# A change to a kernel

A Trainium2 kernel in raw Bass for eight cores. Each change is traced through the code before it is run; then its result is given, and at the end why.

## The reference

~~~python
import math
import jax, jax.numpy as jnp
from jax import lax
import numpy as np
D_MODEL = 1024
BATCH = 4
SEQ = 8192
DEPTH = 1
ATTN_HEADS = 8
HEAD_DIM = 64
ATTN_QK_WIDTH = ATTN_HEADS * 2 * HEAD_DIM
ATTN_V_WIDTH = ATTN_HEADS * 2 * HEAD_DIM
ATTN_WIDTH = ATTN_V_WIDTH
CONV_WIDTH = D_MODEL
CONV_K = 3
N_BRANCHES = 2
NUM_BUCKETS = 32
MAX_DISTANCE = 128
Q_BLOCK = 128
DEEPNORM_ALPHA = (2.0 * DEPTH) ** 0.25
DEEPNORM_BETA = (8.0 * DEPTH) ** -0.25
LN_EPS = 1e-5
RMS_EPS = 1e-5
NEG_INF = -1e30
IN_WIDTHS = [ATTN_QK_WIDTH, ATTN_QK_WIDTH, ATTN_V_WIDTH, ATTN_WIDTH,
             CONV_WIDTH, CONV_WIDTH, CONV_WIDTH, CONV_WIDTH]
IN_SPLITS = [int(s) for s in np.cumsum(IN_WIDTHS)[:-1]]
IN_TOTAL = int(sum(IN_WIDTHS))
kernel_name = "hybrid_diffattn_shortconv_gated_merge"
def layer_norm(x, gain=None, bias=None):
    xf = x.astype(jnp.float32)
    mu = jnp.mean(xf, axis=-1, keepdims=True)
    var = jnp.mean(jnp.square(xf - mu), axis=-1, keepdims=True)
    y = (xf - mu) * lax.rsqrt(var + LN_EPS)
    if gain is not None:
        y = y * gain.astype(jnp.float32) + bias.astype(jnp.float32)
    return y.astype(x.dtype)
def t5_bucket(rel):
    n = jnp.maximum(-rel, 0)
    max_exact = NUM_BUCKETS // 2
    is_small = n < max_exact
    nf = jnp.maximum(n, 1).astype(jnp.float32)
    large = max_exact + (jnp.log(nf / max_exact) / math.log(MAX_DISTANCE / max_exact)
                         * (NUM_BUCKETS - max_exact)).astype(jnp.int32)
    large = jnp.minimum(large, NUM_BUCKETS - 1)
    return jnp.where(is_small, n, large)
def diff_attention(q, k, v, lam, rel_bias):
    b_, s_, _ = q.shape
    nb = s_ // Q_BLOCK
    q = q * (HEAD_DIM ** -0.5)
    q = q.reshape(b_, nb, Q_BLOCK, ATTN_HEADS, 2, HEAD_DIM).transpose(1, 0, 3, 4, 2, 5)
    k = k.reshape(b_, s_, ATTN_HEADS, 2, HEAD_DIM).transpose(0, 2, 3, 1, 4)
    v = v.reshape(b_, s_, ATTN_HEADS, 2 * HEAD_DIM).transpose(0, 2, 1, 3)
    qpos = jnp.arange(s_, dtype=jnp.int32).reshape(nb, Q_BLOCK)
    kpos = jnp.arange(s_, dtype=jnp.int32)
    def block(args):
        q_blk, qp = args
        rel = kpos[None, :] - qp[:, None]
        bias = rel_bias[t5_bucket(rel)].astype(jnp.float32).transpose(2, 0, 1)
        s = jnp.einsum('bhiqd,bhikd->bhiqk', q_blk, k).astype(jnp.float32)
        s = s + bias[None, :, None]
        s = jnp.where((rel <= 0)[None, None, None], s, NEG_INF)
        p = jax.nn.softmax(s, axis=-1)
        a = p[:, :, 0] - lam * p[:, :, 1]
        return jnp.einsum('bhqk,bhkd->bhqd', a.astype(v.dtype), v)
    o = lax.map(block, (q, qpos))
    return o.transpose(1, 0, 3, 2, 4).reshape(b_, s_, ATTN_HEADS, 2 * HEAD_DIM)
def short_conv(bg, cg, xin, conv_w):
    v = cg * xin
    vp = jnp.pad(v, ((0, 0), (CONV_K - 1, 0), (0, 0)))
    s_ = v.shape[1]
    conv = conv_w[0] * vp[:, 0:s_] + conv_w[1] * vp[:, 1:s_ + 1] + conv_w[2] * vp[:, 2:s_ + 2]
    return bg * conv
def hybrid_layer(x, mod, w_in, lq1, lk1, lq2, lk2, subln_gain, rel_bias, conv_w,
                 w_branch, w_gate, b_gate, w_out, ln_gain, ln_bias, lambda_init):
    shift, scale, gate = jnp.split(mod, 3, axis=-1)
    u = layer_norm(x) * (1.0 + scale[:, None]) + shift[:, None]
    proj = jnp.einsum('bsd,de->bse', u, w_in)
    q, k, v, z_a, bg, cg, xin, z_c = jnp.split(proj, IN_SPLITS, axis=-1)
    lam = (jnp.exp(jnp.sum(lq1.astype(jnp.float32) * lk1.astype(jnp.float32)))
           - jnp.exp(jnp.sum(lq2.astype(jnp.float32) * lk2.astype(jnp.float32)))
           + lambda_init)
    o = diff_attention(q, k, v, lam, rel_bias).astype(jnp.float32)
    o = o * lax.rsqrt(jnp.mean(jnp.square(o), axis=-1, keepdims=True) + RMS_EPS)
    o = (o * subln_gain.astype(jnp.float32) * (1.0 - lambda_init)).astype(x.dtype)
    y_attn = o.reshape(x.shape[0], x.shape[1], ATTN_WIDTH) * jax.nn.silu(z_a)
    y_conv = short_conv(bg, cg, xin, conv_w) * jax.nn.silu(z_c)
    g_a, g_c = jnp.split(jax.nn.sigmoid(jnp.einsum('bsd,de->bse', u, w_gate) + b_gate), 2, axis=-1)
    merged = (g_a * jnp.einsum('bse,ed->bsd', y_attn, w_branch[0])
              + g_c * jnp.einsum('bse,ed->bsd', y_conv, w_branch[1]))
    out = jnp.einsum('bsd,de->bse', merged, w_out)
    return layer_norm(DEEPNORM_ALPHA * x + (1.0 + gate[:, None]) * out, ln_gain, ln_bias)
def setup_inputs(seed: int = 0) -> dict:
    key = jax.random.key(seed)
    ks = jax.random.split(key, 24)
    f32 = jnp.float32
    d = D_MODEL
    x = jax.random.normal(ks[0], (BATCH, SEQ, d), f32)
    c = jax.random.normal(ks[1], (BATCH, d), f32)
    w_ada = jax.random.normal(ks[2], (DEPTH, d, 3 * d), f32) * (d ** -0.5) * 0.1
    b_ada = jax.random.normal(ks[3], (DEPTH, 3 * d), f32) * 0.02
    col_scale = [1.0, 1.0, DEEPNORM_BETA, 1.0, 1.0, 1.0, DEEPNORM_BETA, 1.0]
    pieces = [jax.random.normal(kk, (DEPTH, d, wdt), f32) * (d ** -0.5) * sc
              for kk, wdt, sc in zip(jax.random.split(ks[4], len(IN_WIDTHS)), IN_WIDTHS, col_scale)]
    w_in = jnp.concatenate(pieces, axis=-1)
    lambda_q1 = jax.random.normal(ks[5], (DEPTH, HEAD_DIM), f32) * 0.1
    lambda_k1 = jax.random.normal(ks[6], (DEPTH, HEAD_DIM), f32) * 0.1
    lambda_q2 = jax.random.normal(ks[7], (DEPTH, HEAD_DIM), f32) * 0.1
    lambda_k2 = jax.random.normal(ks[8], (DEPTH, HEAD_DIM), f32) * 0.1
    subln_gain = 1.0 + 0.02 * jax.random.normal(ks[9], (DEPTH, 2 * HEAD_DIM), f32)
    rel_bias = jax.random.normal(ks[10], (NUM_BUCKETS, ATTN_HEADS), f32) * 0.3
    conv_w = jax.random.normal(ks[11], (DEPTH, CONV_K, CONV_WIDTH), f32) * (CONV_K ** -0.5)
    w_branch = jax.random.normal(ks[12], (DEPTH, N_BRANCHES, ATTN_WIDTH, d), f32) * (ATTN_WIDTH ** -0.5) * DEEPNORM_BETA
    w_gate = jax.random.normal(ks[13], (DEPTH, d, N_BRANCHES * d), f32) * (d ** -0.5)
    b_gate = jax.random.normal(ks[14], (DEPTH, N_BRANCHES * d), f32) * 0.1
    w_out = jax.random.normal(ks[15], (DEPTH, d, d), f32) * (d ** -0.5) * DEEPNORM_BETA
    ln_gain = 1.0 + 0.02 * jax.random.normal(ks[16], (DEPTH, d), f32)
    ln_bias = 0.02 * jax.random.normal(ks[17], (DEPTH, d), f32)
    return {"x": x, "c": c, "w_ada": w_ada, "b_ada": b_ada, "w_in": w_in,
            "lambda_q1": lambda_q1, "lambda_k1": lambda_k1, "lambda_q2": lambda_q2, "lambda_k2": lambda_k2,
            "subln_gain": subln_gain, "rel_bias": rel_bias, "conv_w": conv_w, "w_branch": w_branch,
            "w_gate": w_gate, "b_gate": b_gate, "w_out": w_out, "ln_gain": ln_gain, "ln_bias": ln_bias}
def reference(x, c, w_ada, b_ada, w_in, lambda_q1, lambda_k1, lambda_q2, lambda_k2,
              subln_gain, rel_bias, conv_w, w_branch, w_gate, b_gate, w_out, ln_gain, ln_bias):
    h = x
    for l in range(DEPTH):
        lambda_init = 0.8 - 0.6 * math.exp(-0.3 * l)
        mod = jnp.einsum('bd,de->be', c, w_ada[l]) + b_ada[l]
        h = hybrid_layer(h, mod, w_in[l], lambda_q1[l], lambda_k1[l], lambda_q2[l], lambda_k2[l],
                         subln_gain[l], rel_bias, conv_w[l], w_branch[l], w_gate[l], b_gate[l],
                         w_out[l], ln_gain[l], ln_bias[l], lambda_init)
    return h
~~~

## The kernel

This version passes the check below. Parts that the changes do not touch are left out, as marked.

~~~python
import math
from contextlib import ExitStack
import numpy as np
import concourse.bass as bass
import concourse.mybir as mybir
from concourse.bass_utils import run_bass_kernel_spmd
F32 = mybir.dt.float32
BF16 = mybir.dt.bfloat16
ALU = mybir.AluOpType
AF = mybir.ActivationFunctionType
AX = mybir.AxisListType
D = 1024
S = 8192
# ... lines 14 to 19 left out
NT = 8
def MM(out, lhsT, rhs, start=True, stop=True):
    return lambda e: e.matmul(out(), lhsT(), rhs(), start=start, stop=stop)
# ... lines 23 to 33 left out
def TT(out, in0, in1, op):
    return lambda e: e.tensor_tensor(out(), in0(), in1(), op)
# ... lines 36 to 39 left out
def STT(out, in0, scalar, in1, op0, op1):
    return lambda e: e.scalar_tensor_tensor(out(), in0(), scalar, in1(), op0, op1)
def CP(out, in_):
    return lambda e: e.tensor_copy(out(), in_())
class Pool:
    def __init__(self, name, units, aps, fifo=True):
        self.name, self.units, self.aps, self.fifo = name, units, aps, fifo
        self.queue, self.ptr = [], 0
class VB:
    __slots__ = ("pool", "slot", "nt", "nd", "ops", "base", "i")
    def __init__(self, pool):
        self.pool, self.slot, self.nt, self.nd = pool, None, 0, 0
        self.ops, self.base = [], []
        self.i = len(pool.queue)
        pool.queue.append(self)
    def ap(self):
        return self.pool.aps[self.slot]
class Op:
    __slots__ = ("engs", "dur", "fns", "dma", "deps", "nwait", "succ", "vbs", "fresh", "prio", "seq", "kind",
                 "pair", "gate", "eng", "start", "end", "idx", "need", "sem", "val", "prev", "lat", "done", "sched",
# ... lines 60 to 68 left out
    def op(self, engs, dur, fns, reads=(), writes=(), prio=5, kind="x", nbytes=0, lat=0.0):
# ... lines 70 to 72 left out
        o.fns = fns if isinstance(fns, list) else [fns]
        o.dma = o.engs[0] == "sp"
        o.prio, o.seq, o.kind, o.nbytes, o.lat = prio, len(self.ops), kind, nbytes, lat
        o.pair, o.gate, o.succ, o.sched, o.done = None, 0.0, [], False, False
        o.need, o.sem, o.val, o.prev, o.idx = False, None, None, 0, 0
        deps, seen, fresh, vbs = [], set(), [], []
        wset = list(dict.fromkeys(writes))
        ws = set(wset)
# ... lines 81 to 111 left out
        o.deps, o.fresh, o.vbs = deps, fresh, vbs
# ... lines 113 to 124 left out
    def dma(self, out, in_, reads=(), writes=(), prio=5, nbytes=65536):
        return self.op("sp", 0.43, (lambda e: e.dma_start(out=out(), in_=in_())), reads, writes, prio, "dma", nbytes)
# ... lines 127 to 137 left out
    last = h.pop()
# ... lines 139 to 176 left out
    st = {"fi": 0, "si": 0, "pi": 0, "fil": 0.0, "mode": "x", "dma": 0.0}
# ... lines 178 to 180 left out
        if o.kind in ("F", "S", "PV"):
# ... lines 182 to 212 left out
        for vb, s_ in taken:
# ... lines 214 to 296 left out
        _, o, a = best
# ... lines 298 to 318 left out
        first = True
# ... lines 320 to 348 left out
def emit(nc, es, order):
# ... lines 350 to 391 left out
    def mk(e):
        def body(eng):
            waited = {}
            for o in by.get(e, ()):
# ... lines 396 to 404 left out
                for k, (sem, val) in w.items():
                    if waited.get(k, 0) < val:
# ... lines 407 to 415 left out
            if e == "sp":
                for i, sem in enumerate(dsems):
# ... lines 418 to 456 left out
def build_nc():
    nc = bass.Bass("TRN2", target_bir_lowering=False, dynamic_dma_scratch_size=1024)
    def din(name, shape, dt=F32):
        return nc.dram_tensor(name, list(shape), dt, kind="ExternalInput").ap()
    x_all = din("x_all", [S, D])
    x_own = din("x_own", [4096, D])
# ... lines 463 to 481 left out
    out = nc.dram_tensor("out", [4096, D], F32, kind="ExternalOutput").ap()
    def scr(name, shape, dt):
        return nc.dram_tensor(name, list(shape), dt, kind="Internal")
    kT_scr = scr("kT_scr", [8, NT, 128, 1024], BF16).ap()
    v_scr = scr("v_scr", [8, NT, 128, 8, 128], BF16).ap()
    q_scr = scr("q_scr", [NT, 8, 128, 512], BF16).ap()
    uT_scr = scr("uT_scr", [NT, 128, 8, 512], BF16).ap()
# ... lines 489 to 495 stand in the diff
        g = Graph()
        def sb(name, shape, dt=F32):
            return es.enter_context(nc.sbuf_tensor(name, list(shape), dt))
        def mkpool(name, n, shape, dt=F32, fifo=True):
            ts = [sb(f"{name}{i}", shape, dt) for i in range(n)]
            return Pool(name, [((name, i),) for i in range(n)], [t[:] for t in ts], fifo)
        PS = [es.enter_context(nc.psum_tensor(f"ps{i}", [128, 1024], F32)) for i in range(4)]
        PSB = [p.bitcast(BF16) for p in PS]
        bank = [PS[b // 2][:, (b % 2) * 512:(b % 2 + 1) * 512] for b in range(8)]
        bankb = [PSB[b // 2][:, (b % 2) * 1024:(b % 2) * 1024 + 512] for b in range(8)]
# ... lines 506 to 519 stand in the diff
        G1h = sb("G1h", [128, D])
        LGT = sb("LGT", [128, 4, 512])
        lg_rep = LGT[:, 0:2].rearrange("p a b -> p (a b)")
        lb_rep = LGT[:, 2:4].rearrange("p a b -> p (a b)")
        lv = sb("lv", [128, 4, 64])
        lsm = sb("lsm", [128, 8])
        neglam = sb("neglam", [128, 1])
        gain04 = sb("gain04", [128, 1])
# ... lines 528 to 537 left out
        PX = mkpool("X", 2, [128, D])
        PST = mkpool("ST", 2, [128, 1024])
        PXN = mkpool("XN", 8, [128, D], BF16)
        PSM = mkpool("SM", 6, [128, 16])
        UT = sb("UT", [128, 8, 2, 8, 64], BF16)
        BIG = sb("BIG", [128, 4, 8, 512], BF16)
        PBIG = Pool("BIG", [(("BIG", i, 0), ("BIG", i, 1)) for i in range(4)], [BIG[:, i] for i in range(4)])
        PUT = Pool("UT", [tuple(("UT", i) for i in range(8)), tuple(("BIG", i, o) for i in (2, 3) for o in range(2))],
                   [UT[:], BIG[:, 2:4].rearrange("p a b c -> p (a b c)").rearrange(
                       "p (k o t s) -> p k o t s", k=8, o=2, t=8)])
        PUT1 = Pool("UT", PUT.units[:1], PUT.aps[:1])
# ... lines 549 to 554 stand in the diff
        PVS = mkpool("VS", 3, [128, 512], BF16)
        PBT = sb("PBT", [128, 8, 2, 512], BF16)
        PPB = Pool("PB", [(("PB", i),) for i in range(8)], [PBT[:, i] for i in range(8)])
        QST = sb("QST", [128, 7, 2, 512], BF16)
        PQS = Pool("QS", [(("QS", i),) for i in range(7)], [QST[:, i] for i in range(7)])
        POE = mkpool("OE", 3, [128, 2, 512])
        PTH = mkpool("TH", 4, [128, 512], fifo=False)
# ... lines 562 to 564 left out
        PTA = Pool("TA", [(("TA", i),) for i in range(7)], [TAT[:, i] for i in range(7)])
        PX0 = Pool("X0", list(PX.units) + [(("PB", i), ("PB", i + 1)) for i in (0, 2, 4, 6)] +
# ... lines 567 to 591 left out
        def A(t):
            return lambda: t
        SEQ = {}
        def ld(t, src, key, prio=0, nb=65536, after=()):
# ... lines 596 to 602 left out
        def memset(t, v, key, n=0.2):
            g.op("dve", n, (lambda e: e.memset(t, v)), [], [(key, 0)], 0)
        memset(rba[32:33, :], -30000.0, "rba1")
# ... lines 606 to 614 stand in the diff
            return vb.ap().bitcast(F32)
        def ada():
            rows_ = [pse() for _ in range(4)]
            for k in range(8):
                w = bigvb()
# ... lines 620 to 623 left out
                for n in range(4):
                    g.op("pe", 0.9, MM((lambda vb=rows_[n]: bank[vb.ap()][0:1, :]), A(ccol[:, k:k + 1]), wv(n),
                                       start=(k == 0), stop=(k == 7)), [(w, 0), ("ccol", 0)], [(rows_[n], 0)],
                         kind="F")
            cvb = pse()
            for n in (2, 3, 0, 1):
# ... lines 630 to 632 left out
                fns = [MM((lambda b=4 * n + i_: bank[cvb.ap()][:, b:b + 1]),
# ... lines 634 to 639 left out
        def ln_block(src, pr=6, px=None):
            xb, xn, sm = VB(px or PX), VB(PXN), VB(PSM)
# ... lines 642 to 652 left out
            g.op("dve", 0.81, (lambda e: e.tensor_scalar(xn.ap(), xb.ap(), sm.ap()[:, 12:13], sm.ap()[:, 14:15],
                                                         ALU.subtract, ALU.mult)),
                 [(xb, 0), (sm, 2), (sm, 3)], [(xn, 0)], pr)
            return xn
        def ln_tile(j, ts=range(8)):
            SEQ.setdefault(("xn", j), []).extend(
                [ln_block(x_all[(8 * j + t) * 128:(8 * j + t + 1) * 128, :], 2 if j < 2 else 6, PX0 if j < 2 else PX)
                 for t in ts])
# ... lines 661 to 669 stand in the diff
                if name[0] == "wo":
                    def v2(f):
                        return lambda: f().rearrange("p (k c) -> p k c", k=2)
                    gs = G1h[:, name[1] * 512:(name[1] + 1) * 512]
                    g.op("dve", 1.25, TT(v2(w.ap), v2(s_.ap), A(gs.unsqueeze(1).broadcast_to([128, 2, 512])), ALU.mult),
                         [(s_, 0), ("G1h", name[1])], [(w, 0)], 4)
                else:
                    flex((0.98, 0.70), ACTV(w.ap, s_.ap, AF.Copy), CP(w.ap, s_.ap), [(s_, 0)], [(w, 0)], 4)
# ... lines 678 to 684 stand in the diff
            def f(e):
                return fa(e) if o.eng == "act" else fd(e)
            o.fns = [f]
            return o
        def fevac(dst, src, reads, writes, prio=2, scale=None, durs=(0.6, 0.69)):
            if scale is None:
                flex(durs, ACTV(dst, src, AF.Copy), CP(dst, src), reads, writes, prio)
            else:
                flex(durs, ACTV(dst, src, AF.Copy, scale=scale), TS(dst, src, scale, None, ALU.mult),
                     reads, writes, prio)
        def fgroup(vb, mms, reads):
            step = 2
            for i in range(0, len(mms), step):
                sub = mms[i:i + step]
                rd = []
                for r in reads[i:i + step]:
                    rd += r
                g.op("pe", sum(m[1] for m in sub), [m[0] for m in sub], rd, [(vb, 0)], kind="F")
        def pse():
            return VB(PSE if SEQ.get("wide") else PSF)
        def mm8(lhs, rhs, reads, n=512):
            vb = pse()
            mms, rds = [], []
# ... lines 708 to 713 left out
        def wcol(w):
            return lambda k: (lambda: w.ap()[:, k * 128:(k + 1) * 128])
        def t_groups(j, halves=(0, 1)):
# ... lines 717 to 720 left out
            for hf in halves:
                for k in range(8):
                    vb = pse()
                    fns = [TR((lambda vb=vb, b=b: bankb[vb.ap()][:, b * 128:(b + 1) * 128]),
                              (lambda x=xns[4 * hf + b], k=k: x.ap()[:, k * 128:(k + 1) * 128]), A(ident[:]))
                           for b in range(4)]
                    g.op("pe", 0.24, fns, [(xns[4 * hf + b], 0) for b in range(4)] + [("ident", 0)], [(vb, 0)],
                         kind="F")
                    def o_(k=k, hf=hf):
                        return uT.ap()[:, k, :, hf * 4:(hf + 1) * 4, :].rearrange("p o t s -> p t o s")
                    def i_(vb=vb):
# ... lines 732 to 736 left out
            if 1 in halves:
                g.dma(A(uT_scr[j]), (lambda: uT.ap()[:, :, 0].rearrange("p k t s -> p k (t s)")),
                      reads=[(uT, k, hf) for k in range(8) for hf in range(2)], writes=[("uTs", j)], prio=4,
                      nbytes=1 << 20)
        def k_group(m, js):
            w = wunit(("k", m))
            for j in js:
                uT = SEQ["uT", j]
                ks = VB(PKS0 if j < 2 else PKS)
# ... lines 746 to 752 left out
        def v_group(hc, ws, j, parts=(0, 1, 2, 3)):
# ... lines 754 to 779 left out
        def attention(j):
            slots_all = SEQ.setdefault("slots", [])
            for h in range(8):
                q = VB(PQ)
                g.dma(q.ap, A(q_scr[j, h]), reads=[("q", j, h)], writes=[(q, 0)], prio=1, nbytes=1 << 17)
                pvb = VB(PSV)
                sums = []
                first = [True]
                for c in range(j + 1):
# ... lines 789 to 803 left out
                    for si, pieces in enumerate(slots):
                        last = c == j and si == 4
                        ps, pb = VB(PSS), VB(PPB)
                        fns, dur = [], 0.0
# ... lines 808 to 824 left out
                        for (t, lo, hi, dl, mk_) in pieces:
# ... lines 826 to 829 left out
                            def pa(pb=pb, dl=dl, w_=w_):
# ... lines 831 to 834 left out
                        fns, dur = [], 0.0
# ... lines 836 to 846 left out
                        if c < j:
                            if si % 2 == 1:
                                qa = VB(PQS)
# ... lines 850 to 865 left out
                        elif si > 0:
                            for (t, lo, hi, dl, mk_) in pieces:
                                n = hi - lo
                                def da(d=pbs[0], lo=lo, hi=hi):
                                    return d.ap()[:, :, lo:hi]
                                def sa(pb=pb, dl=dl, n=n):
                                    return pb.ap()[:, :, dl:dl + n]
# ... lines 873 to 918 stand in the diff
            sq = VB(PTH)
            def hl(i_):
                return lambda: sq.ap().bitcast(BF16)[:, i_ * 512:(i_ + 1) * 512]
            g.op("act", 0.6, ACTV(hl(0), (lambda: oe.ap()[:, 0, :]), AF.Square), [(oe, 0)], [(sq, 0)], 4)
            g.op("dve", 0.69, TT((lambda: oe.ap()[:, 1, :]), (lambda: oe.ap()[:, 0, :]), (lambda: oe.ap()[:, 0, :]),
                                 ALU.mult), [(oe, 0)], [(oe, 1)], 4)
            g.op("dve", 0.69, TT(hl(1), (lambda: oe.ap()[:, 1, :]), hl(0), ALU.subtract), [(oe, 1), (sq, 0)],
                 [(sq, 1)], 4)
            sv = VB(PSF)
            fns = [MM((lambda f=f: bank[sv.ap()][:, f:f + 1]),
                      (lambda f=f, i_=i_: hl(i_)().rearrange("p (q f) -> p q f", f=4)[:, :, f]),
                      A(ones_b[:, 0:1]), start=(i_ == 0), stop=(i_ == 1)) for f in range(4) for i_ in range(2)]
            g.op("pe", 0.5, fns, [(sq, 0), (sq, 1), ("ones_b", 0)], [(sv, 0)], kind="SQ", prio=1)
            g.op("dve", 0.15, STT((lambda: hs.ap()[:, 16:20]), (lambda: bank[sv.ap()][:, 0:4]), 1.0 / 128.0,
# ... lines 933 to 951 stand in the diff
            g.dma(A(o_scr[j][:, h, :]), on.ap, reads=[(on, 0)], writes=[("o", j, h)], prio=3, nbytes=1 << 17)
        def uview(vb, k):
            return lambda: vb.ap()[:, k, :]
        def conv_items(j):
            st = {}
            def begin():
                st["u"] = bigvb()
                SEQ["up", j] = st["u"]
                g.dma((lambda: st["u"].ap()), A(uT_scr[j]), reads=[("uTs", j)], writes=[(st["u"], 0)], prio=2,
                      nbytes=1 << 20)
# ... lines 962 to 968 left out
            def cx(cb):
# ... lines 970 to 972 left out
                cs = VB(PTA)
# ... lines 974 to 982 left out
                if j == 0:
                    uh = SEQ["uh"]
                    vb = VB(PSF)
                    mms, rds = [], []
# ... lines 987 to 1027 left out
            items = []
# ... lines 1029 to 1039 left out
        def merge_items(j):
            st = {}
            def za(m):
# ... lines 1043 to 1056 left out
                oT = st["o"]
# ... lines 1058 to 1072 left out
            def gb(m):
                if m == 0:
                    st["m"] = bigvb()
                tha = gate("ga", m, m)
                thc = gate("gc", 8 + m, m)
                st["th"] = (tha, thc)
            def br(m):
                tha, thc = st["th"]
                branch("pa", st["o"], tha, m)
                branch("pc", SEQ["yc", j], thc, m)
                mT = st["m"]
# ... lines 1084 to 1100 stand in the diff
                    g.op("dve", 0.75, STT(rv, (lambda cs=cs: xo.ap()[:, cs]), ALPHA, bf(vb), ALU.mult, ALU.add),
                         [(xo, 0), (vb, 0)], [(rr, hc)], 2)
                    g.op("dve", 0.665, (lambda e, hc=hc, rv=rv: e.bn_stats(sm.ap()[:, hc * 6:(hc + 1) * 6], rv())),
                         [(rr, hc)], [(sm, hc)], 4)
                g.op("dve", 0.21, (lambda e: e.bn_aggr(sm.ap()[:, 12:14], sm.ap()[:, 0:12])),
                     [(sm, 0), (sm, 1)], [(sm, 2)], 4)
                g.op("dve", 0.1, TS(lambda: sm.ap()[:, 14:15], lambda: sm.ap()[:, 13:14], LN_EPS, None, ALU.add),
                     [(sm, 2)], [(sm, 3)], 4)
                g.op("pool", 0.55, TT(lambda: sm.ap()[:, 14:15], lambda: sm.ap()[:, 14:15], A(mhalf[:, 0:1]), ALU.pow),
                     [("mhalf", 0)], [(sm, 3)], 4)
                g.op("dve", 1.22, (lambda e: e.scalar_tensor_tensor(rr.ap(), rr.ap(), sm.ap()[:, 12:13], lg_rep,
                                                                    ALU.subtract, ALU.mult)),
                     [(sm, 2), (SEQ["lg"], 0)], [(rr, 0), (rr, 1)], 4)
                g.op("dve", 1.22, (lambda e: e.scalar_tensor_tensor(rr.ap(), rr.ap(), sm.ap()[:, 14:15], lb_rep,
                                                                    ALU.mult, ALU.add)),
                     [(sm, 3), (SEQ["lg"], 1)], [(rr, 0), (rr, 1)], 4)
                g.dma(A(out[r0:r0 + 128, :]), rr.ap, reads=[(rr, 0), (rr, 1)], writes=[("out", r0)], prio=3,
                      nbytes=1 << 19)
# ... lines 1119 to 1155 stand in the diff
            if j == NT - 1:
# ... lines 1157 to 1164 stand in the diff
            fts = [VB(POE), VB(POE)]
            def ft_(h):
                return fts[h // 4].ap().rearrange("p a b -> p (a b)").bitcast(BF16).rearrange(
                    "p (h n) -> p h n", h=4)
            g.dma((lambda: aug.ap()[0:33, 0:512]), A(a_aug), writes=[(aug, 0)], prio=1)
            g.op("dve", 0.1, TS(A(nrb[:]), A(nrb[:]), -1.0, None, ALU.mult), [], [("nrb", 0)], 0)
            g.op("dve", 1.2, CP((lambda: rbrep.ap()[0:33].rearrange("p a (h n) -> p (a h) n", h=4)),
                                A(rba[:, :].unsqueeze(2).broadcast_to([33, 8, 128]))),
                 [("rba0", 0), ("rba1", 0)], [(rbrep, 0)], 0)
            for h in range(8):
                vb = pse()
                g.op("pe", 0.9, MM(bf(vb), (lambda h=h: rbrep.ap()[0:33, h // 4, (h % 4) * 128:(h % 4 + 1) * 128]),
# ... lines 1177 to 1182 stand in the diff
                        qd = 2 * o + io
# ... lines 1184 to 1196 stand in the diff
            late = [("modc", 7)]
            ld(lv[:], lamv, "lv", prio=1, after=late)
            ld(gain04[:], gain_col, "gain04", prio=1, nb=512, after=late)
            g.op("dve", 0.1, TS(A(gain04[:]), A(gain04[:]), 0.5 * (1.0 - LAMBDA_INIT), None, ALU.mult), [],
                 [("gain04", 0)], 1)
            g.op("dve", 0.3, TT(A(lv[:, 0, :]), A(lv[:, 0, :]), A(lv[:, 1, :]), ALU.mult), [], [("lv", 0)], 1)
# ... lines 1203 to 1217 left out
        def halo_t():
# ... lines 1219 to 1221 left out
            for hf in range(2):
                vb = pse()
                fns = [TR((lambda vb=vb, b=b: bankb[vb.ap()][:, b * 128:(b + 1) * 128]),
# ... lines 1225 to 1232 left out
        def gate_g1():
# ... lines 1234 to 1236 left out
            for hc in range(2):
                vb = pse()
                for kq in range(2):
# ... lines 1240 to 1242 left out
                    for kk in range(4):
                        k = kq * 4 + kk
                        g.op("pe", 0.9, MM(bf(vb), (lambda k=k: cr.ap()[:, k * 128:(k + 1) * 128]),
                                           (lambda w=w, kk=kk: w.ap().rearrange("p a b -> p (a b)").bitcast(F32)[
                                               :, kk * 512:(kk + 1) * 512]),
                                           start=(k == 0), stop=(k == 7)), [(w, 0), (cr, 0)], [(vb, 0)], kind="F")
                cs = slice(hc * 512, (hc + 1) * 512)
                g.op("dve", 0.7, TT(A(G1h[:, cs]), bf(vb), (lambda cs=cs: bg_.ap()[:, cs]), ALU.add),
                     [(vb, 0), (bg_, 0)], [("G1h", hc)], 2)
                g.op("dve", 0.5, TS(A(G1h[:, cs]), A(G1h[:, cs]), 1.0, 0.5, ALU.add, ALU.mult), [], [("G1h", hc)], 4)
        nslots = [8 * (8 * j + 5) for j in range(NT)]
# ... lines 1254 to 1260 stand in the diff
            r = (lo + hi) / 2
            if sum(max(0.0, r * n_ - k_) for n_, k_ in zip(nslots, kvq)) < ab_total:
                lo = r
            else:
# ... lines 1265 to 1271 stand in the diff
        vw = [v_weights(0)]
        ln_tile(0, range(4, 8))
        vw.append(v_weights(1))
        ln_tile(1)
        lam()
        for j in range(2):
            if j == 1:
                SEQ["wide"] = False
            for hf in range(2):
# ... lines 1281 to 1286 stand in the diff
            q_group(m, (0, 1))
        SEQ["st"] = PST
        late_consts()
        ab = []
        for j in range(NT):
# ... lines 1292 to 1345 left out
def make_in_maps(inp):
# ... lines 1347 to 1397 left out
    for half in range(2):
        sft = 64 * (2 * half - 1)
        a = np.zeros((33, 512), np.float32)
        for qd, base_n in enumerate((0, 128, sft, 128 + sft)):
# ... lines 1402 to 1409 left out
    for core in range(NCORES):
        b, half = core // 2, core % 2
        xb = x[b].reshape(64, 2, 64, D)
        x_own = np.ascontiguousarray(xb[:, half].reshape(4096, D))
# ... lines 1414 to 1440 left out
    outp = np.empty((4, S, D), np.float32)
    for core in range(NCORES):
        b, half = core // 2, core % 2
# ... lines 1444 to 1446 left out
~~~

## The check

Each version is built for the chip and then run in the instruction-level simulator with its race detector on. The run must end, and the outputs must be finite and agree with the reference within bounds. A version can fail by a data race, a semaphore race, a deadlock, NaN or inf, wrong values, a read of memory that it has not written, or a refusal by the build. The simulator fills memory that was never written with NaN and refuses most reads of bytes that still belong to an earlier tile.

## Change 1, to the kernel above

~~~diff
--- before.py
+++ after.py
@@ -489,7 +489,6 @@
     o_scr = scr("o_scr", [NT, 128, 8, 512], BF16).ap()
     w_bf = scr("w_bf", [NU, 128, 1024], BF16).ap()
     m_scr = scr("m_scr", [8 * 4 * MSTR], BF16)
-    l_scr = scr("l_scr", [NT, 8, 2, 512], F32).ap()
     rho_scr = scr("rho_scr", [NT, 8, 128, 4], F32)
     s_scr = scr("s_scr", [NT, 8, 128, 4], F32)
     with ExitStack() as es:
@@ -506,14 +505,13 @@
         PSS = Pool("PSS", [(0, 1), (2, 3)], [PS[0][:], PS[1][:]], fifo=True)
         PSV = Pool("PSV", [(4, 5)], [PS[2][:]], fifo=True)
         PSF = Pool("PSF", [(6,), (7,)], [6, 7], fifo=False)
-        PSA = Pool("PSA", [(b,) for b in range(6)], [0, 1, 2, 3, 4, 5], fifo=False)
         PSE = Pool("PSE", [(b,) for b in (6, 7, 4, 5, 0, 1, 2, 3)], [6, 7, 4, 5, 0, 1, 2, 3], fifo=False)
         def bf(vb):
             return lambda: bank[vb.ap()]
         ident_f = sb("ident_f", [128, 128])
         ident = sb("ident", [128, 128], BF16)
         ones_b = sb("ones_b", [128, 1], BF16)
-        onesAB = sb("onesAB", [128, 2, 128], BF16)
+        ones_f = sb("ones_f", [128, 128])
         mhalf = sb("mhalf", [128, 4])
         modc = sb("modc", [128, 16])
         scale1 = sb("scale1", [128, 8])
@@ -549,6 +547,8 @@
         PW = mkpool("W", 11, [128, 1024], BF16)
         PK = mkpool("K", 4, [128, 1024], BF16)
         PV_ = mkpool("V", 4, [128, 8, 128], BF16)
+        PWT = Pool("WT", list(PK.units) + list(PV_.units),
+                   list(PK.aps) + [a.rearrange("p t d -> p (t d)") for a in PV_.aps])
         PQ = mkpool("Q", 3, [128, 512], BF16)
         PKS = mkpool("KS", 3, [128, 8, 2, 64], BF16)
         PQS_ = mkpool("QB", 4, [128, 512], BF16)
@@ -606,9 +606,7 @@
         memset(ones_b[:], 1.0, "ones_b")
         memset(mhalf[:], -0.5, "mhalf")
         memset(one_f[:], 1.0, "one_f")
-        memset(onesAB[:], 0.0, "onesz")
-        g.op("dve", 0.1, (lambda e: e.memset(onesAB[:, 0, 0:64], 1.0)), [("onesz", 0)], [("onesA", 0)], 0)
-        g.op("dve", 0.1, (lambda e: e.memset(onesAB[:, 1, 64:128], 1.0)), [("onesz", 0)], [("onesB", 0)], 0)
+        memset(ones_f[:], 1.0, "ones_f")
         def bigvb():
             return VB(PBIG)
         def f32view(vb):
@@ -661,9 +659,9 @@
         uses = {}
         def wunit(name):
             u = UID[name]
-            w = VB(PW)
+            w = VB(PWT if SEQ.get("tail") else PW)
             uses[u] = n = uses.get(u, 0) + 1
-            first = 2 if name[0] in ("k", "v", "q") else 1
+            first = 2 if name[0] == "v" else 1
             if n <= first:
                 s_ = VB(SEQ.get("st", PST))
                 g.dma(s_.ap, A(wpk[u]), reads=[SEQ.get("after", ("ada", 5))], writes=[(s_, 0)], prio=2, nbytes=1 << 19)
@@ -678,7 +676,7 @@
                 if n == first:
                     g.dma(A(w_bf[u]), w.ap, reads=[(w, 0)], writes=[("wbf", u)], prio=4, nbytes=1 << 18)
             else:
-                g.dma(w.ap, A(w_bf[u]), reads=[("wbf", u)], writes=[(w, 0)], prio=2, nbytes=1 << 18)
+                g.dma(w.ap, A(w_bf[u]), reads=[("wbf", u)] + ([("attn", 0)] if SEQ.get("tail") else []), writes=[(w, 0)], prio=2, nbytes=1 << 18)
             return w
         def flex(durs, fa, fd, reads, writes, prio):
             o = g.op(("act", "dve"), durs, None, reads, writes, prio)
@@ -873,46 +871,50 @@
                                 g.op("dve", 0.16 + n / 960.0, TT(da, da, sa, ALU.add), [(pb, 0)], [(pbs[0], 0)], 3)
                     if c == j:
                         sums = [pbs[0]]
-                lvb, le = VB(PSF), VB(PTH)
-                nsum = len(sums)
-                for i, qa in enumerate(sums):
-                    fns = [MM(bf(lvb), A(onesAB[:, mp, :]), (lambda qa=qa, mp=mp: qa.ap()[:, mp, :]),
-                              start=(i == 0 and mp == 0), stop=(i == nsum - 1 and mp == 1)) for mp in range(2)]
-                    rd = [(qa, 0), ("onesA", 0), ("onesB", 0)]
-                    if i == 0:
-                        rd += [(x, 0) for x in sums[1:]]
-                    g.op("pe", 0.431, fns, rd, [(lvb, 0), (le, 1)] if i == 0 else [(lvb, 0)], kind="L", prio=1)
-                head_norm(j, h, pvb, lvb, le)
+                lvb, qa = VB(PSF), sums[0]
+                fns = [MM((lambda i_=i_, lvb=lvb: bank[lvb.ap()][:, i_:i_ + 1]),
+                          (lambda i_=i_, qa=qa: qa.ap()[:, i_ // 4, :].rearrange("p (q f) -> p q f", f=4)[:, :, i_ % 4]),
+                          A(ones_b[:, 0:1])) for i_ in range(8)]
+                g.op("pe", 0.5, fns, [(qa, 0), ("ones_b", 0)], [(lvb, 0)], kind="L", prio=1)
+                head_norm(j, h, pvb, lvb)
         def pair_add(dst, a, b):
             g.op("dve", 0.69, TT(dst.ap, a.ap, b.ap, ALU.add), [(a, 0), (b, 0)], [(dst, 0)], 3)
         def acc_add(dst, a):
             g.op("dve", 0.69, TT(dst.ap, dst.ap, a.ap, ALU.add), [(a, 0)], [(dst, 0)], 3)
-        def head_norm(j, h, pvb, lvb, le):
+        def spread(hs, c0, key):
+            dg, vb = VB(PTH), VB(PSF)
+            g.op("dve", 0.69, TT((lambda: dg.ap().rearrange("k (p f) -> k p f", f=4)),
+                                 A(ident_f[:].unsqueeze(2).broadcast_to([128, 128, 4])),
+                                 (lambda: hs.ap()[:, c0:c0 + 4].unsqueeze(1).broadcast_to([128, 128, 4])), ALU.mult),
+                 [(hs, key), ("ident_f", 0)], [(dg, 0)], 0)
+            g.op("pe", 0.95, MM(bf(vb), A(ones_f[:]), dg.ap), [(dg, 0), ("ones_f", 0)], [(vb, 0)], kind="BC", prio=0)
+            return vb, bf(vb)
+        def head_norm(j, h, pvb, lvb):
+            end = j == NT - 1 and h == 7
             oe, hs = VB(POE0 if j < 2 else POE), VB(PHS)
             for mp in range(2):
                 fevac((lambda mp=mp: oe.ap()[:, mp, :]), (lambda mp=mp: pvb.ap()[:, mp * 512:(mp + 1) * 512]),
                       [(pvb, 0)], [(oe, mp)], prio=1)
-            fevac((lambda: le.ap()[0:65, :]), (lambda: bank[lvb.ap()][0:65, :]), [(lvb, 0)], [(le, 0)], prio=1)
+            g.op("dve", 0.15, CP((lambda: hs.ap()[:, 0:8]), (lambda: bank[lvb.ap()][:, 0:8])), [(lvb, 0)], [(hs, 0)], 1)
             key = (j, h)
-            g.dma(A(l_scr[j, h]), (lambda: le.ap()[0:65:64, :]), reads=[(le, 0)], writes=[("l",) + key], prio=0,
-                  nbytes=4096)
-            g.dma((lambda: hs.ap()[:, 0:8].rearrange("p (m f) -> p m f", m=2)),
-                  A(l_scr[j, h].rearrange("m (p f) -> p m f", f=4)), reads=[("l",) + key], writes=[(hs, 0)], prio=0,
-                  nbytes=4096)
             g.op("dve", 0.2, (lambda e: e.reciprocal(hs.ap()[:, 8:12], hs.ap()[:, 4:8])), [(hs, 0)], [(hs, 1)], 4)
             g.op("dve", 0.15, (lambda e: e.scalar_tensor_tensor(hs.ap()[:, 8:12], hs.ap()[:, 0:4], neglam[:, 0:1],
                                                                hs.ap()[:, 8:12], ALU.mult, ALU.mult)),
                  [(hs, 0), ("neglam", 0)], [(hs, 1)], 4)
-            g.dma(A(rho_scr.ap()[j, h]), (lambda: hs.ap()[:, 8:12]), reads=[(hs, 1)], writes=[("rho",) + key], prio=0,
-                  nbytes=4096)
-            rb = VB(PTH)
             off = (j * 8 + h) * 512
-            g.dma(rb.ap, A(bass.AP(rho_scr, off, [[0, 128], [1, 512]])), reads=[("rho",) + key], writes=[(rb, 0)],
-                  prio=0, nbytes=1 << 18)
+            if end:
+                rb, rba_ = spread(hs, 8, 1)
+            else:
+                g.dma(A(rho_scr.ap()[j, h]), (lambda: hs.ap()[:, 8:12]), reads=[(hs, 1)], writes=[("rho",) + key],
+                      prio=0, nbytes=4096)
+                rb = VB(PTH)
+                rba_ = rb.ap
+                g.dma(rb.ap, A(bass.AP(rho_scr, off, [[0, 128], [1, 512]])), reads=[("rho",) + key],
+                      writes=[(rb, 0)], prio=0, nbytes=1 << 18)
             g.op("dve", 0.15, (lambda e: e.scalar_tensor_tensor(hs.ap()[:, 12:16], hs.ap()[:, 0:4], RMS_EPS,
                                                                hs.ap()[:, 0:4], ALU.mult, ALU.mult)),
                  [(hs, 0)], [(hs, 2)], 4)
-            g.op("dve", 0.69, TT((lambda: oe.ap()[:, 1, :]), (lambda: oe.ap()[:, 1, :]), rb.ap, ALU.mult),
+            g.op("dve", 0.69, TT((lambda: oe.ap()[:, 1, :]), (lambda: oe.ap()[:, 1, :]), rba_, ALU.mult),
                  [(rb, 0)], [(oe, 1)], 4)
             g.op("dve", 0.69, TT((lambda: oe.ap()[:, 0, :]), (lambda: oe.ap()[:, 0, :]), (lambda: oe.ap()[:, 1, :]),
                                  ALU.add), [(oe, 1)], [(oe, 0)], 4)
@@ -933,19 +935,20 @@
                                   (lambda: hs.ap()[:, 12:16]), ALU.mult, ALU.add), [(hs, 2), (sv, 0)], [(hs, 3)], 1)
             g.op("pool", 1.0, TT((lambda: hs.ap()[:, 20:24]), (lambda: hs.ap()[:, 16:20]), A(mhalf[:]), ALU.pow),
                  [(hs, 3), ("mhalf", 0)], [(hs, 4)], 4)
+            if end:
+                sbv, sba = spread(hs, 20, 4)
+                def last():
+                    ot = SEQ["oT", j]
+                    g.op("dve", 0.75, STT((lambda: ot.ap()[:, h, :]), (lambda: oe.ap()[:, 0, :]), gain04[:, 0:1],
+                                          sba, ALU.mult, ALU.mult),
+                         [(oe, 0), (sbv, 0), ("gain04", 0)], [(ot, h)], 0)
+                SEQ["last"] = last
+                return
             g.dma(A(s_scr.ap()[j, h]), (lambda: hs.ap()[:, 20:24]), reads=[(hs, 4)], writes=[("s",) + key], prio=0,
                   nbytes=4096)
             sbv = VB(PTH)
             g.dma(sbv.ap, A(bass.AP(s_scr, off, [[0, 128], [1, 512]])), reads=[("s",) + key], writes=[(sbv, 0)],
                   prio=0, nbytes=1 << 18)
-            if j == NT - 1 and h == 7:
-                def last():
-                    ot = SEQ["oT", j]
-                    g.op("dve", 0.75, STT((lambda: ot.ap()[:, h, :]), (lambda: oe.ap()[:, 0, :]), gain04[:, 0:1],
-                                          sbv.ap, ALU.mult, ALU.mult),
-                         [(oe, 0), (sbv, 0), ("gain04", 0)], [(ot, h)], 4)
-                SEQ["last"] = last
-                return
             on = VB(PON)
             g.op("dve", 0.75, STT(on.ap, (lambda: oe.ap()[:, 0, :]), gain04[:, 0:1], sbv.ap, ALU.mult, ALU.mult),
                  [(oe, 0), (sbv, 0), ("gain04", 0)], [(on, 0)], 4)
@@ -1084,17 +1087,19 @@
                 g.op("dve", 0.7, TT((lambda: mT.ap()[:, m, :]), (lambda: tha.ap()[:, 0:512]),
                                     (lambda: thc.ap()[:, 0:512]), ALU.add), [(tha, 0), (thc, 0)], [(mT, m)], 4)
             def outp(a):
+                tail = j == NT - 1
+                SEQ["tail"] = tail
                 if a == 0:
                     st["wo"] = [[wunit(("wo", hc, q)) for q in range(4)] for hc in range(2)]
                 mT = st["m"]
-                xo, rr, sm = VB(PST), VB(PX), VB(PSM)
+                xo, rr, sm = VB(PX0 if tail else PST), VB(PX0 if tail else PX), VB(PSM)
                 r0 = j * 512 + a * 128
-                g.dma(xo.ap, A(x_own[r0:r0 + 128, :]), writes=[(xo, 0)], prio=2, nbytes=1 << 19)
+                g.dma(xo.ap, A(x_own[r0:r0 + 128, :]), reads=[("attn", 0)] if tail else [], writes=[(xo, 0)], prio=2, nbytes=1 << 19)
                 for hc in range(2):
                     ws = st["wo"][hc]
                     vb = mm8((lambda k: (lambda: mT.ap()[:, k, a * 128:(a + 1) * 128])),
                              (lambda k, ws=ws: (lambda: ws[k // 2].ap()[:, (k % 2) * 512:(k % 2 + 1) * 512])),
-                             lambda k: [(ws[k // 2], 0), (mT, k)])
+                             lambda k: [(ws[k // 2], 0), (mT, k, a // 2) if tail else (mT, k)])
                     cs = slice(hc * 512, (hc + 1) * 512)
                     def rv(cs=cs):
                         return rr.ap()[:, cs]
@@ -1119,37 +1124,30 @@
             def early(m):
                 st["th", m] = (gate("ga", m, m), gate("gc", 8 + m, m))
                 branch("pc", SEQ["yc", j], st["th", m][1], m)
-            def late():
-                st["m"] = bigvb()
-                mT = st["m"]
-                ws = [wunit(("pa", m)) for m in range(8)]
-                vbs = [VB(PSA) for _ in range(6)] + [VB(PSF) for _ in range(2)]
-                ot = st["o"]
-                def mm(m, k):
-                    return MM(bf(vbs[m]), wcol(ws[m])(k), uview(ot, k), start=(k == 0), stop=(k == 7))
-                def early_k(m):
-                    for ks in ((0, 1), (2, 3), (4, 5), (6,)):
-                        g.op("pe", 0.2155 * len(ks), [mm(m, k) for k in ks],
-                             [(ws[m], 0), ("attn", 0)] + [(ot, k) for k in ks], [(vbs[m], 0)], kind="F")
-                for m in range(6):
-                    early_k(m)
+            def half(hf):
+                if hf == 0:
+                    st["m"] = bigvb()
+                    st["pa"] = [wunit(("pa", m)) for m in range(8)]
+                mT, ot = st["m"], st["o"]
+                cs = slice(256 * hf, 256 * hf + 256)
                 for m in range(8):
-                    if m >= 6:
-                        early_k(m)
-                    g.op("pe", 0.2155, mm(m, 7), [(ws[m], 0), (ot, 7)], [(vbs[m], 0)], kind="F")
+                    w = st["pa"][m]
+                    vb = pse()
+                    mms = [(MM((lambda vb=vb: bank[vb.ap()][:, 0:256]), wcol(w)(k),
+                               (lambda k=k: ot.ap()[:, k, cs]), start=(k == 0), stop=(k == 7)), 0.11) for k in range(8)]
+                    fgroup(vb, mms, [[(w, 0), (ot, k), ("attn", 0)] for k in range(8)])
                     tha, thc = st["th", m]
-                    g.op("dve", 0.75, STT((lambda tha=tha: tha.ap()[:, 0:512]), (lambda tha=tha: tha.ap()[:, 0:512]),
-                                          1.0, bf(vbs[m]), ALU.add, ALU.mult), [(vbs[m], 0)], [(tha, 0)], 2)
-                    g.op("dve", 0.7, TT((lambda m=m: mT.ap()[:, m, :]), (lambda tha=tha: tha.ap()[:, 0:512]),
-                                        (lambda thc=thc: thc.ap()[:, 0:512]), ALU.add), [(tha, 0), (thc, 0)],
-                         [(mT, m)], 4)
+                    g.op("dve", 0.45, STT((lambda tha=tha: tha.ap()[:, cs]), (lambda tha=tha: tha.ap()[:, cs]),
+                                          1.0, (lambda vb=vb: bank[vb.ap()][:, 0:256]), ALU.add, ALU.mult),
+                         [(vb, 0)], [(tha, 0)], 2)
+                    g.op("dve", 0.43, TT((lambda m=m: mT.ap()[:, m, cs]), (lambda tha=tha: tha.ap()[:, cs]),
+                                         (lambda thc=thc: thc.ap()[:, cs]), ALU.add), [(tha, 0), (thc, 0)],
+                         [(mT, m, hf)], 2)
             items = []
             if j == NT - 1:
                 items += [(5.25, lambda m=m: early(m)) for m in range(8)]
             for m in range(8):
                 items.append((1.75, lambda m=m: za(m)))
-            if j == NT - 1:
-                items.append((14.0, late))
             for m in range(8 if j < NT - 1 else 0):
                 items.append((3.5, lambda m=m: gb(m)))
                 items.append((3.5, lambda m=m: br(m)))
@@ -1157,8 +1155,13 @@
                 def widen():
                     SEQ["wide"] = True
                 items.append((0.0, widen))
-            for a in range(4):
-                items.append((3.5, lambda a=a: outp(a)))
+                for hf in range(2):
+                    items.append((7.0, lambda hf=hf: half(hf)))
+                    for a in (2 * hf, 2 * hf + 1):
+                        items.append((3.5, lambda a=a: outp(a)))
+            else:
+                for a in range(4):
+                    items.append((3.5, lambda a=a: outp(a)))
             return items
         def masks():
             aug, rbrep = VB(PTH), VB(POE)
@@ -1177,6 +1180,8 @@
                                    (lambda: aug.ap()[0:33, 0:512])), [(rbrep, 0), (aug, 0)], [(vb, 0)], kind="F")
                 g.op("act", 0.69, ACTV((lambda h=h: ft_(h)[:, h % 4, :]), bf(vb), AF.Exp, bias=nrb[:, h:h + 1]),
                      [(vb, 0), ("nrb", 0)], [(fts[h // 4], h)], 1)
+            return fts, ft_
+        def masks2(fts, ft_):
             for o in range(2):
                 for io in range(2):
                     for hg in range(2):
@@ -1184,13 +1189,14 @@
                         g.dma(A(bass.AP(m_scr, (16 * hg + qd) * MSTR, [[129, 64], [4 * MSTR, 4], [1, 127]])),
                               (lambda o=o, qd=qd, hg=hg: ft_(4 * hg)[o * 64:(o + 1) * 64, :,
                                                                      qd * 128:qd * 128 + 127]),
-                              reads=[(fts[hg], 4 * hg + h) for h in range(4)], writes=[("m", qd, hg)], prio=1)
+                              reads=[(fts[hg], 4 * hg + h) for h in range(4)] + [("uTs", 0)], writes=[("m", qd, hg)],
+                              prio=5)
             for o in range(2):
                 for io in range(2):
                     qd = 2 * o + io
                     g.dma(A(M[o * 64:(o + 1) * 64, :, io * 64:(io + 1) * 64]),
                           A(bass.AP(m_scr, qd * MSTR + 63, [[128, 64], [4 * MSTR, 8], [1, 64]])),
-                          reads=[("m", qd, 0), ("m", qd, 1)], writes=[("Mq", qd)], prio=1)
+                          reads=[("m", qd, 0), ("m", qd, 1)], writes=[("Mq", qd)], prio=3)
             g.op("dve", 0.1, (lambda e: e.tensor_copy(lsm[:, 6:7], M[:, 0, 0:1])), [("Mq", q_) for q_ in range(4)],
                  [("M", 0), ("lsm6", 0)], 0)
         def lam():
@@ -1254,7 +1260,7 @@
         kvq = [(16 * 0.24 + 40 * 1.724) if 1 < j < NT - 1 else 0.0 for j in range(NT)]
         nslots[0] = nslots[1] = 0
         nslots[2], nslots[3] = 0.8 * nslots[2], 0.8 * nslots[3]
-        NE = 2
+        NE = 7
         ab_total = NT * 80 * 1.75 - (24 + 3 * (8 - NE)) * 1.75
         lo, hi = 0.0, 3.0
         for _ in range(50):
@@ -1265,7 +1271,7 @@
                 hi = r
         budget = [max(0.0, r * n_ - k_) for n_, k_ in zip(nslots, kvq)]
         SEQ["wide"] = True
-        masks()
+        fts, ft_ = masks()
         ada()
         SEQ["st"] = PST0
         ln_tile(0, range(4))
@@ -1281,6 +1287,8 @@
                 t_groups(j, (hf,))
                 for hc in range(2):
                     v_group(hc, vw[hc], j, (2 * hf, 2 * hf + 1))
+            if j == 0:
+                masks2(fts, ft_)
         g0 = g.filtime
         for m in range(8):
             k_group(m, (0, 1))
~~~

### Trace

1. The hunks in order.
 - `l_scr` is removed, and so is pool `PSA`.
 - `onesAB` (bf16, 2×128) becomes `ones_f` (fp32, 128).
 - `PWT` is added over the `K` and `V` units.
 - The memsets change to match.
 - `wunit` picks `PWT` when `SEQ["tail"]` is set, `first` is 2 only for `v`, and the tail reload also reads `("attn", 0)`.
 - `attention` replaces the `onesAB` row sums with eight one-column matmuls into a PSF bank.
 - `spread` is new: DVE into a PTH tile, then PE into a PSF bank.
 - `head_norm` loses `le` and the `l_scr` trip. For j=7, h=7 it uses `spread` in place of two DRAM round trips.
 - `outp` uses `PX0` in the tail and the key `(mT, k, a // 2)`.
 - `late` becomes `half(hf)`, placed after `widen`.
 - `masks` is split and `masks2` runs after tile 0.
 - `NE` goes from 2 to 7.

2. SBUF space: `onesAB` took 2×128×2 = 512 bytes per partition, and `ones_f` takes 128×4 = 512. `PWT` is built from existing units and aps. Space is unchanged.

3. Row sums. Does `sums[0]` hold everything? The kept lines `if c == j:` / `sums = [pbs[0]]` run at the last c for every j, so the list always has one entry, and the old loop also ran once.
 - For i_=0 the stationary operand is `qa.ap()[:, 0, :]` viewed as (q f) with f=0, shape [128,128], step 4. The moving operand is `ones_b` [128,1].
 - The output is [128,1] at column 0, with value q = the sum over p of qa[p, 4q].
 - For i_=5, map 1 and f=1 give column 5. For i_=7, column 7.
 - Each column is a single start-and-stop matmul, so bits cleared by the next start destroy no data. The Trainium skill's PSUM page says that a start clears bits and not data, and nothing here accumulates afterwards.

4. Does `hs[:, 0:8]` keep its old meaning? Formerly `l_scr` was read back as `"m (p f) -> p m f"`, so column 4m+f of partition p held l[m, 4p+f]. The new column `i_` = 4·mp+f holds the same element. `CP` reads `(lvb, 0)` and writes `(hs, 0)`, and the reciprocal reads `(hs, 0)`. The copy is fp32 from PSUM to SBUF on VectorE. Values and ordering hold.

5. `spread`. dg[k, 4p+f] = ident[k,p]·hs[k, c0+f]. With `ones_f` stationary, every output row m gets the sum over k, which is hs[p, c0+f] at column 4p+f.
 - That is the layout the broadcast DMA produced from `rho_scr` at [p,4].
 - The output is 512 fp32, exactly one bank, and both operands are fp32.
 - The first call has c0=8, key 1, written by the rho `scalar_tensor_tensor`. The second has c0=20, key 4, written by the Pool power op.
 - `ones_f` is written by the memset under `("ones_f", 0)`. The loading line of `ident_f` is left out.

6. Operand legality in the end case: `oe[:,1,:]` times `rba_` has one SBUF and one PSUM tensor input. `last` has `oe` in SBUF, `gain04` as a pointer scalar and `sba` in PSUM. The PSUM page allows VectorE one PSUM tensor input, and both instructions have one. The name `rba_` is assigned in both branches before its use.

7. Can PSF (banks 6 and 7) wedge the last head? `lvb` goes free after the copy. Then `rb`, `sv` and `sbv` take a bank in turn: `rb` is last read by the TT on `oe[:,1]`, which precedes the squares; `sv` is read by the STT giving `hs[:,16:20]`, which precedes the power and the second `spread`.
 - The chain therefore needs one bank at a time.
 - A competing filler is `half(0)`, m=0, whose k=7 step reads `(ot, 7)` from `last`. If it has started it holds one bank.
 - If fillers go in order (the `fi` index suggests so, but the scheduler is left out), m=1 cannot take the other. The chain still has a bank, so no cycle appears.
 - PTH has four slots with `fifo=False`; `dg`, `sq` and `dg` replace `le`, `rb`, `sq` and `sbv`, so that demand falls.

8. `half` by hand. hf=0 has cs 0:256, hf=1 has cs 256:512.
 - For each m, eight matmuls [128,128]×[128,256] go to `bank[...][:, 0:256]`; `fgroup` makes four ops of two, with start at k=0 and stop at k=7.
 - The STT makes (tha+1)·sum over cs, then the TT writes `mT[:, m, cs]` under `(mT, m, hf)`. In hf=1, columns 256:512 of `tha` are still the gate's values, because hf=0 wrote only 0:256.
 - `outp` for a=0,1 reads columns 0:256 under key hf=0, since a//2 = 0. For a=2,3 it reads 256:512 under hf=1.
 - Three-part keys on a VB already exist as `(uT, k, hf)`. Reader and writer agree.

9. Wide banks: `widen` now precedes `half`, so `pse()` can pick banks 0–5 that attention uses. Each `fgroup` entry reads `("attn", 0)`, as the old `early_k` did on the same banks. PSE names the same unit numbers as PSS and PSV. The writer of `("attn", 0)` is left out, but the replaced code relied on the same key.

10. Tail pools. `SEQ["tail"]` becomes true at `outp(0)` of j=7, after `half(0)` took eight `pa` units from `PW` (11 slots). The eight `wo` units then take `PWT`, which has 4+4 = 8 slots.
 - Each is [128,1024] bf16; the V aps [128,8,128] flatten to 1024. The view with k=2 and c=512 fits.
 - The reload reads `("attn", 0)`, and `PWT` names the same units as the K and V pools. `wo` was used for earlier j, so the `w_bf` branch applies.

11. `PX0` in the tail: the queue is xo0, rr0, xo1, rr1, and so on, with at least six slots of X and PB pairs printed. `xo` waits for `("attn", 0)`, and the PB pairs in `PX0` name the same units as the PB pool. If allocation is in queue order, xo1 waits until rr0 is first written; rr0 needs only xo0 and the matmul. There is no circular wait.

12. `first`: the k and q units now store bf16 at n=1, and the n=2 load reads `("wbf", u)`, which that store writes. For `v`, n=1 and n=2 stage from `wpk` and n=2 stores. The branch `n == first` still fires exactly once.

13. `masks2`: `fts` hold two of three POE tiles until the DMAs, which now wait for `("uTs", 0)`. That store is written by `t_groups(0, (1,))`, emitted before `masks2` in the j=0 trip. Could early staging need those bytes? `PST0` and `POE0` are left out. If `PST0` aliased OE and insisted on such a slot, the v weights needed between the two halves would close a cycle; no printed line shows that. M is first needed in `attention`, which follows.

14. `NE = 7`: it enters `ab_total` and unseen lines. All eight `early` items were already built with 16 gate tiles live together, so capacity exists; whether attention contends for those tiles when seven start early is left out. `late` also vanished from the items list, whose consumer is unseen.

15. Weighing: arithmetic, keys and operand rules all close. What remains is a possible scheduling deadlock in unseen pools, from `NE` or from the held `fts`. The riskiest new access is the tail's reuse of K, V and PB bytes, closed by the unit numbers that the tail pools share with K, V and PB, not by `reads=[("wbf", u)] + ([("attn", 0)] ...)` or by the same key on `xo` alone. The forecast is a pass.

Verdict before the run: it passes the check (chance of passing: 77 in 100).

### Result

The version passed the check. It also gave the right result on a Trainium2 chip.

## Why change 1 passed

A near version produced NaN or inf:

~~~text
NonfiniteError: PBT has 66 nan elements, 0.40283203125%
~~~

From that version to this one (the hunks that bear on the fault; 9 others are left out):

~~~diff
--- before.py
+++ after.py
@@ -872,6 +873,6 @@
                         sums = [pbs[0]]
                 lvb, qa = VB(PSF), sums[0]
-                fns = [MM((lambda i_=i_: bank[lvb.ap()][:, i_:i_ + 1]),
-                          (lambda i_=i_: qa.ap()[:, i_ // 4, :].rearrange("p (q f) -> p q f", f=4)[:, :, i_ % 4]),
+                fns = [MM((lambda i_=i_, lvb=lvb: bank[lvb.ap()][:, i_:i_ + 1]),
+                          (lambda i_=i_, qa=qa: qa.ap()[:, i_ // 4, :].rearrange("p (q f) -> p q f", f=4)[:, :, i_ % 4]),
                           A(ones_b[:, 0:1])) for i_ in range(8)]
                 g.op("pe", 0.5, fns, [(qa, 0), ("ones_b", 0)], [(lvb, 0)], kind="L", prio=1)
~~~

The eight row-sum matmuls could most easily have broken through late binding. `attention` rebinds `lvb, qa = VB(PSF), sums[0]` for each of eight heads, while the functions in `fns` call `ap()` only when instructions are emitted, after `vb.slot` is set. The line that keeps it right is `lambda i_=i_, lvb=lvb:`, with `qa=qa` in the operand below it. This rule is Python's and comes from the code.

The near version bound only `i_`. Every head of one `attention(j)` call then addressed the last head's PB tile and PSF bank, while the declared reads and writes, and so the waits, named its own.

Its message fits. 66 elements at 0.40283203125% is 16384 = 128 × 128, the stationary view of `qa`, and `PBT` is the array behind `PB`. Likely the NaNs are old fp32 rows: `PX0` lends PB pairs to x, and with stride 4 the view for `i_` = 0 takes only low halves of fp32 words, about 1 in 256 of which reads as bf16 with an all-ones exponent, or 64 of 16384. The message does not name the instruction or head. The replaced code was protected by `qa=qa, mp=mp` and by `bf(lvb)`, which binds its argument at the call.

The trace in hindsight. The forecast was right. Steps 3 and 4 decided the row sums by layout, values and keys, but never asked when `lvb` and `qa` are looked up, so the place where the near version broke went untested. The pass settles for the built schedule the doubts left in steps 7, 13 and 14: the PSF banks, the held `fts` and `NE = 7` caused no deadlock. Steps 5, 9, 13 and 14 leaned on left-out lines (`ident_f`, the writer of `("attn", 0)`, `PST0`, the `NE` consumer), and step 7 guessed at filler order.

To carry over. When a change adds deferred functions inside a loop that rebinds the tile names they use, check that each such name is bound as a default argument or through a helper call; declared reads and writes do not show which tile the function will address.
